# Hybrid step: state-space layer, gated short convolution, RMS norms

A Trainium2 kernel in raw Bass, and a series of changes to it. Each change is traced through the code, then its result is given.

The sync engine streams weight chunks into the two slots of `raw`; the scalar engine rounds each chunk into `whi` and the Pool engine stores the remainder in `wlo`, each with four slots. The tensor engine projects the activations with these pairs into PSUM bank pairs, and in the state-space layer the scalar engine evacuates them and applies tanh, exp and square. There the loop runs over four groups, and for each group the vector engine does the convolutions, the gating factors and the state recurrences, while Pool weighs, gates and sums squares. An output projection, a short-convolution layer over 16 channel tiles, a second output projection and a final norm follow. All order between engines comes from counted semaphores, many with an initial credit, such as `pool.sem_inc(lo_done, SLOT)` and `pool.sem_inc(sqs_done, 1)`.

## The inputs

The reference program's inputs, by name, type and shape:

~~~text
x_prompt: float32 [1, 512, 1024]
x_sample: float32 [8, 1, 1024]
state_ssm: float32 [1, 8, 32, 64, 128]
state_ssm_conv: float32 [1, 8, 3, 3072]
state_sconv: float32 [1, 8, 2, 2048]
norm_w: float32 [2, 1024]
final_norm_w: float32 [1024]
ssd_w_in: float32 [1, 1024, 5152]
ssd_conv_w: float32 [1, 4, 3072]
ssd_conv_b: float32 [1, 3072]
ssd_dt_bias: float32 [1, 32]
ssd_A_log: float32 [1, 32]
ssd_D: float32 [1, 32]
ssd_norm_w: float32 [1, 2048]
ssd_w_out: float32 [1, 2048, 1024]
sc_w_in: float32 [1, 1024, 8192]
sc_conv_w: float32 [1, 3, 2048]
sc_w_out: float32 [1, 2048, 1024]
~~~

## The kernel

This version passes the check below. Parts that the changes do not touch are left out, as marked.

~~~python
from contextlib import ExitStack
import concourse.bass as bass
from concourse import mybir
F32 = mybir.dt.float32
F32R = mybir.dt.float32r
ALU = mybir.AluOpType
ACT = mybir.ActivationFunctionType
AX = mybir.AxisListType.X
ds = bass.ds
P = 128
D = 1024
SEQ = 512
NB = 8
T = SEQ + NB
TH = T // 2
KT = D // P
DI = 2048
HEADS, HD, GROUPS, NS = 32, 64, 4, 128
Q = 128
NC = SEQ // Q
XBC = DI + 2 * GROUPS * NS
TILES = DI // P
STEPS = TILES // GROUPS
CT_TILES = XBC // P
EPS = 1e-5
TAPS0, TAPS1 = 4, 3
RAW, SLOT = 2, 4
# ... lines 28 to 33 left out
ORDER = ["B", "C", "x0", "x1", "z0", "x2", "z1", "x3", "z2", "z3"]
CONVED = ["B", "C", "x0", "x1", "x2", "x3"]
# ... lines 36 to 38 left out
CHUNKS = OUT1 + 16
def hybrid_step(nc, ins, outs):
    x_prompt, x_sample = ins["x_prompt"], ins["x_sample"]
    with ExitStack() as ctx:
        def sb(name, shape, dt=F32):
            return ctx.enter_context(nc.sbuf_tensor(name, shape, dt))
        def sem(name):
            return ctx.enter_context(nc.semaphore(name))
        bank = [ctx.enter_context(nc.psum_tensor(f"bank{i}", [P, 512], F32)) for i in range(8)]
# ... lines 48 to 58 left out
        BT = sb("BT", [P, CONV0])
        CT = sb("CT", [P, CONV0])
# ... lines 61 to 116 left out
        SMN = 4 + 2 * NB
# ... lines 118 to 122 left out
        def cw0(k, t):
            return colA[:, ds(k * CT_TILES + t, 1)]
        def cb0(t):
            return colA[:, ds(TAPS0 * CT_TILES + t, 1)]
        n0 = TAPS0 * CT_TILES + CT_TILES
        n1, nf, ng, c1 = 0, KT, 2 * KT, 2 * KT + TILES
        a_dram = nc.dram_tensor("a_rows", [HEADS, SEQ], F32, kind="Internal").ap()
        sm_dram = nc.dram_tensor("small_rows", [HEADS, 4 + 2 * NB], F32, kind="Internal").ap()
        bc_dram = nc.dram_tensor("bc_rows", [GROUPS, NB, 2 * NS], F32, kind="Internal").ap()
# ... lines 132 to 170 left out
        zt_done, sz_done, gate_done, sq_done, sqs_done = (sem(n) for n in ("zt_done", "sz_done", "gate_done", "sq_done", "sqs_done"))
        tail_t, tail_c, tail_st = sem("tail_t"), sem("tail_c"), sem("tail_st")
        stat_mm, rs_sqrt, rs_done, ys_done = sem("stat_mm"), sem("rs_sqrt"), sem("rs_done"), sem("ys_done")
        y_hi, y_lo = sem("y_hi"), sem("y_lo")
        out_mm, out_evac, evac_a = sem("out_mm"), sem("out_evac"), sem("evac_a")
        u_done, cg_free, xin_free, z_free, bg_free = (sem(n) for n in ("u_done", "cg_free", "xin_free", "z_free", "bg_free"))
        cs1_done, tail1_done, tap1, sl_done, slr_done, c2_done = (sem(n) for n in ("cs1_done", "tail1_done", "tap1", "sl_done", "slr_done", "c2_done"))
        wf_done, fin_tr, fin_ev, col_sq, col_rms, col_rcp, y_st = (sem(n) for n in ("wf_done", "fin_tr", "fin_ev", "col_sq", "col_rms", "col_rcp", "y_st"))
        direct_st = sem("direct_st")
        turnstile, turnstile_p = sem("turnstile"), sem("turnstile_p")
        block = ctx.enter_context(nc.Block())
        def dec4(row):
            return row[:, DEC0:DEC0 + NB * TAPS0].rearrange("p (b k) -> p b k", k=TAPS0)
        def dec_conv(row):
            return row[:, DEC0:CONV0:TAPS0]
        def group_half(G, gg):
            return 2 * G + gg
        @block.sync
        def _(sp):
            def load(n, i, src):
                slot = i % RAW
                count = sp.snap(n + (1 + SLOT - RAW))
                sp.wait_ge(hi_done, count)
                sp.sem_inc(turnstile, 1)
                sp.wait_ge(lo_done, count)
                sp.sem_inc(turnstile, 1)
                k = src.shape[1]
                sp.dma_start(raw[:, slot, :].rearrange("p (k n) -> p k n", k=k), src).then_inc(raw_in[slot], 16)
            for t in range(4):
                sp.dma_start(x_nat[t], x_prompt[0, t * P:(t + 1) * P, :]).then_inc(x_in[t], 16)
            sp.dma_start(dwr[:, :, :], w_in0[:, :, DI + XBC:DI + XBC + HEADS]).then_inc(dtw_in, 16)
            with sp.Fori(0, GROUPS // 2) as G:
                for gg in range(2):
                    g = group_half(G, gg)
                    for m, what in enumerate(ORDER):
                        if what == "B":
                            col = g * NS + 2 * DI
                        elif what == "C":
                            col = g * NS + (2 * DI + GROUPS * NS)
                        else:
                            col = g * (STEPS * P) + (int(what[1]) * P + (DI if what[0] == "x" else 0))
                        i = gg * 10 + m
                        load(G * 20 + i, i, w_in0[:, :, ds(sp.snap(col), P)])
            def load_out(base, w):
                with sp.Fori(0, 2) as half:
                    for c in range(8):
                        load(half * 8 + (base + c), c, w[:, 2 * c:2 * c + 2, ds(sp.snap(half * 512), 512)])
            load_out(OUT0, w_out0)
            with sp.Fori(0, TILES) as j:
                for m, part in enumerate((1, 2, 0, 3)):
                    load(j * 4 + (IN1 + m), m, w_in1[:, :, ds(sp.snap(j * P + part * DI), P)])
            load_out(OUT1, w_out1)
            sp.dma_start(outs["new_ssm_conv_s"][0, :, 0:PRE0 - 1, :], ins["state_ssm_conv"][0, :, 1:PRE0, :]).then_inc(direct_st, 16)
            sp.dma_start(outs["new_sconv_s"][0, :, 0:PRE1 - 1, :], ins["state_sconv"][0, :, 1:PRE1, :]).then_inc(direct_st, 16)
            sp.wait_ge(tail_c, 1)
            cp = outs["new_ssm_conv_p"][0, 0].rearrange("r (t c) -> (r t) c", c=P)
            csv = outs["new_ssm_conv_s"][0, :, PRE0 - 1, :].rearrange("b (t c) -> b t c", c=P)
            sp.dma_start(cp, tb0[0:72, 0, :]).then_inc(tail_st, 16)
            sp.dma_start(csv[0], tb0[72:96, 0, :]).then_inc(tail_st, 16)
            for b in range(1, NB):
                i, o = (b + 3) // 4, (b + 3) % 4 * CT_TILES
                sp.dma_start(csv[b], tb0[o:o + CT_TILES, i, :]).then_inc(tail_st, 16)
            sp.wait_ge(tail_c, 2)
            sp.dma_start(outs["new_sconv_p"][0, 0].rearrange("r (t c) -> (r t) c", c=P), tb1[0:32, 0, :]).then_inc(tail_st, 16)
            ssv = outs["new_sconv_s"][0, :, PRE1 - 1, :].rearrange("b (t c) -> b t c", c=P)
            for b in range(NB):
                i, o = (b + 2) // 5, (b + 2) % 5 * TILES
                sp.dma_start(ssv[b], tb1[o:o + TILES, i, :]).then_inc(tail_st, 16)
            for t in range(5):
                sp.wait_ge(fin_ev, t + 1)
                sp.wait_ge(evac_a, t + 1)
                if t < 4:
                    sp.dma_start(outs["y_prompt"][0, t * P:(t + 1) * P, :], x_nat[t]).then_inc(y_st, 16)
                else:
                    sp.dma_start(outs["y_sample"][:, 0, :], x_nat[4]).then_inc(y_st, 16)
            sp.wait_ge(y_st, 5 * 16)
            sp.wait_ge(tail_st, 18 * 16)
            sp.wait_ge(direct_st, 2 * 16)
        @block.gpsimd
        def _(pool):
            pool.memset(ident[:, :], 0.0).then_inc(consts, 1)
            pool.memset(mask[:, :], 1.0).then_inc(consts, 1)
            pool.wait_ge(consts, 2)
            pool.affine_select(out=ident[:, :], in_=ident[:, :], compare_op=ALU.not_equal, fill=1.0, base=0,
                               pattern=[[-1, P]], channel_multiplier=1).then_inc(consts, 1)
            pool.affine_select(out=mask[:, :], in_=mask[:, :], compare_op=ALU.is_ge, fill=0.0, base=0,
                               pattern=[[1, Q]], channel_multiplier=-1).then_inc(consts, 1)
            pool.memset(ones[:, :], 1.0).then_inc(consts, 1)
            pool.memset(eps[:, :], EPS).then_inc(consts, 1)
            pool.memset(ext[:, :, 0:PRE0], 0.0).then_inc(consts, 1)
            pool.memset(sqs[:, :, :], 0.0).then_inc(consts, 1)
            pool.sem_inc(lo_done, SLOT)
            pool.sem_inc(sqs_done, 1)
            def low(n, slot, turn):
                pool.wait_ge(hi_done, n + (1 + SLOT))
                pool.wait_ge(raw_in[slot % RAW], turn)
                pool.tensor_tensor(wlo[:, slot, :], raw[:, slot % RAW, :], whi[:, slot, :].bitcast(F32), ALU.subtract).then_inc(lo_done, 1)
            pool.wait_ge(dtw_hi, 1)
            pool.tensor_tensor(dwl[:, :, :], dwr[:, :, :], dwh[:, :, :].bitcast(F32), ALU.subtract).then_inc(dtw_lo, 1)
            for n in range(SLOT):
                if n == SLOT - 1:
                    pool.wait_ge(dt_mm, 1)
                low(n, n, (n // RAW + 1) * 16)
            with pool.Fori(0, GROUPS // 2) as G:
                for gg in range(2):
                    g = group_half(G, gg)
                    def next_low(m):
                        i = gg * 10 + m
                        pool.wait_ge(proj_done, G * 20 + (i + 1))
                        low(G * 20 + (i + SLOT), i % SLOT, G * 160 + ((i + SLOT) // RAW + 1) * 16)
                    def weigh(q):
                        pool.wait_ge(xd_done, g * 4 + (q + 1))
                        scale = dte[:, :, ds(g * 8 + 2 * q, 2)].unsqueeze(3).broadcast_to([P, NC, 2, HD])
                        pool.sem_inc(turnstile_p, 1)
                        pool.tensor_tensor(xdd[:, :, :].rearrange("p c (h d) -> p c h d", h=2),
                                           xd[:, :, :].rearrange("p c (h d) -> p c h d", h=2), scale, ALU.mult).then_inc(xdd_done, 1)
                    def inject(q):
                        pool.wait_ge(dtx_done, g * 4 + (q + 1))
                        if q == 0:
                            pool.wait_ge(bcbc_in, g * 16 + 16)
                        pool.tensor_tensor(tdec[:, :, :], bcbc[:, :, 0, :], dtx[:, :].unsqueeze(2).broadcast_to([P, NB, NS]),
                                           ALU.mult).then_inc(t1_done, 1)
                    def read_out(q):
                        pool.wait_ge(st_new, g * 4 + (q + 1))
                        pool.tensor_tensor(tdec[:, :, :], st[:, q % 2, :].rearrange("p (b n) -> p b n", n=NS),
                                           bcbc[:, :, 1, :], ALU.mult).then_inc(t2_done, 1)
                    def gate(q):
                        pool.wait_ge(sz_done, g * 4 + (q + 2))
                        pool.wait_ge(y_done, g * 4 + (q + 1))
                        pool.wait_ge(ydec_done, g * 4 + (q + 1))
                        yt = ybuf[:, ds(g * 4 + q, 1), :].squeeze(1)
                        pool.sem_inc(turnstile_p, 1)
                        pool.tensor_tensor(yt, yt, zh[:, q % 2, :], ALU.mult).then_inc(gate_done, 1)
                    def add_squares(q):
                        pool.wait_ge(sq_done, g * 4 + (q + 1))
                        if q > 0:
                            pool.wait_ge(sqs_done, g * 4 + (q + 1))
                        ss = sqs[:, ds(g, 1), :].squeeze(1)
                        pool.sem_inc(turnstile_p, 1)
                        pool.tensor_tensor(ss, ss, sqb[:, :], ALU.add).then_inc(sqs_done, 1)
                    if gg == 0:
                        pass
                    for m in range(4):
                        next_low(m)
                    weigh(0)
                    next_low(4)
                    inject(0)
                    next_low(5)
# ... lines 319 to 340 left out
            with pool.Fori(0, 2) as half:
                for c in range(8):
                    pool.wait_ge(proj_done, half * 8 + (OUT0 + c + 1))
                    low(half * 8 + (OUT0 + c + SLOT), c % SLOT, half * 64 + ((OUT0 + c + SLOT) // RAW + 1) * 16)
            for k in range(KT):
                pool.wait_ge(sq_done, TILES + k + 1)
                if k == 0:
                    pool.wait_ge(ys_done, TILES)
                    pool.tensor_copy(sqs[:, 0, :], sqb[:, :]).then_inc(sqs_done, 1)
                else:
                    pool.wait_ge(sqs_done, TILES + k + 1)
                    pool.tensor_tensor(sqs[:, 0, :], sqs[:, 0, :], sqb[:, :], ALU.add).then_inc(sqs_done, 1)
            with pool.Fori(0, TILES) as j:
                for m in range(4):
                    pool.wait_ge(proj_done, j * 4 + (IN1 + m + 1))
                    low(j * 4 + (IN1 + m + SLOT), m, j * 32 + ((IN1 + m + SLOT) // RAW + 1) * 16)
            for n in range(OUT1, CHUNKS - SLOT):
                pool.wait_ge(proj_done, n + 1)
                low(n + SLOT, n % SLOT, ((n + SLOT) // RAW + 1) * 16)
        @block.scalar
        def _(act):
# ... lines 362 to 382 left out
            def high(n, slot, turn):
                act.wait_ge(raw_in[slot % RAW], turn)
                act.activation(whi[:, slot, :], raw[:, slot % RAW, :], ACT.Copy).then_inc(hi_done, 1)
            for t in range(5):
                rows = P if t < 4 else NB
# ... lines 388 to 390 left out
                act.activation(sqj[0:rows, :], x_nat[t], ACT.Square, accum_out=ssq[0:rows, t:t + 1]).then_inc(ssq_done, 1)
            act.wait_ge(consts, 8)
            act.wait_ge(ssq_done, 5)
            act.activation(ssq[:, 0:4], ssq[:, 0:4], ACT.Sqrt, scale=1.0 / D, bias=eps[:, 0:1]).then_inc(rms_done, 1)
            act.activation(ssq[0:NB, 4:5], ssq[0:NB, 4:5], ACT.Sqrt, scale=1.0 / D, bias=eps[0:NB, 0:1]).then_inc(rms_done, 1)
            act.wait_ge(dtw_in, 16)
            act.activation(dwh[:, :, :], dwr[:, :, :], ACT.Copy).then_inc(dtw_hi, 1)
            for k in range(KT):
# ... lines 399 to 441 left out
            with act.Fori(0, GROUPS // 2) as G:
                for gg in range(2):
                    g = group_half(G, gg)
                    def split_next(m):
                        i = gg * 10 + m
                        high(G * 20 + (i + SLOT), i % SLOT, G * 160 + ((i + SLOT) // RAW + 1) * 16)
                    def evac_conv(m, tile):
                        i = gg * 10 + m
                        e = CONVED.index(ORDER[m])
                        b0, b1 = bank[2 * (m % 2)], bank[2 * (m % 2) + 1]
                        row = ext[:, e % 2, :]
                        act.wait_ge(proj_done, G * 20 + (i + 1))
                        act.activation(row[:, PRE0:PRE0 + TH], b0[:, 0:TH], ACT.Copy)
                        act.activation(row[:, PRE0 + TH:PRE0 + SEQ], b1[:, 0:SEQ - TH], ACT.Copy)
                        act.activation(dec4(row)[:, :, PRE0], b1[:, SEQ - TH:TH], ACT.Copy)
                        act.activation(tail0[:, :, ds(tile, 1)].squeeze(2), b1[:, SEQ - TH - PRE0:TH], ACT.Copy)
                        act.activation(dec4(row)[:, :, 0:PRE0], cst0[:, ds(tile, 1), :, :].squeeze(1), ACT.Copy).then_inc(proj_free, 1)
                        split_next(m)
                    def tanh_conv(e):
                        act.wait_ge(conv_done, g * 6 + (e + 1))
                        act.wait_ge(silu_done, g * 6 + (e + 1))
                        act.activation(thx[:, :], acc[:, :], ACT.Tanh).then_inc(tanh_done, 1)
                    def evac_z(m, q):
                        i = gg * 10 + m
                        b0, b1 = bank[2 * (m % 2)], bank[2 * (m % 2) + 1]
                        act.wait_ge(proj_done, G * 20 + (i + 1))
                        act.activation(zh[:, q % 2, 0:TH], b0[:, 0:TH], ACT.Copy, scale=0.5)
                        act.activation(zh[:, q % 2, TH:T], b1[:, 0:TH], ACT.Copy, scale=0.5).then_inc(proj_free, 1)
                        split_next(m)
                        act.wait_ge(proj_free, G * 20 + (i + 1 + 2))
                        act.wait_ge(sz_done, g * 4 + (q + 1))
                        act.activation(th[:, :], zh[:, q % 2, :], ACT.Tanh).then_inc(zt_done, 1)
                    def load_abc(q):
                        act.wait_ge(ech_done, g * 4 + (q + 1))
                        act.dma_start(abc[:, :, :], a_dram[ds(g * 8 + 2 * q, 2), :].partition_broadcast(P)).then_inc(abc_in, 16)
# ... lines 477 to 486 left out
                    def decay_channels(q):
                        act.wait_ge(yo_done, g * 4 + (q + 1))
                        act.activation(ech[0:HD, :], abc[0:HD, 0, :], ACT.Exp)
                        act.activation(ech[HD:P, :], abc[HD:P, 1, :], ACT.Exp).then_inc(ech_done, 1)
                    def final_state(q):
                        act.wait_ge(fin_t, g * 4 + (q + 1))
                        act.wait_ge(fin_st, g * 64 + 16 * (q + 1))
                        act.activation(finb[:, :], bank[5][:, 0:NS], ACT.Copy).then_inc(fin_done, 1)
                        act.wait_ge(fin_done, g * 4 + (q + 2))
                        act.dma_start(fin_out[ds(g * 512 + q * P, P), :], finb[:, :]).then_inc(fin_st, 16)
                    def load_state(q):
                        act.wait_ge(st_st[q % 2], g * 32 + 16 * (q // 2 + 1))
                        act.dma_start(st[:, q % 2, :].rearrange("p (b n) -> p b n", n=NS),
                                      st_in[ds(g * 512 + q * P, P), :, :]).then_inc(st_ld[q % 2], 16)
                    def store_state(q):
                        act.wait_ge(st_new, g * 4 + (q + 1))
                        act.dma_start(st_out[ds(g * 512 + q * P, P), :, :],
                                      st[:, q % 2, :].rearrange("p (b n) -> p b n", n=NS)).then_inc(st_st[q % 2], 16)
                    def squares(q):
                        act.wait_ge(gate_done, g * 4 + (q + 1))
                        act.wait_ge(sqs_done, g * 4 + (q + 1))
                        act.activation(sqb[:, :], ybuf[:, ds(g * 4 + q, 1), :].squeeze(1), ACT.Square).then_inc(sq_done, 1)
                    load_abc(0)
                    evac_conv(0, g + TILES)
                    load_state(0)
                    tanh_conv(0)
                    evac_conv(1, g + (TILES + GROUPS))
                    load_state(1)
                    tanh_conv(1)
                    decay(0)
                    decay_channels(0)
                    load_abc(1)
                    evac_conv(2, g * 4)
                    tanh_conv(2)
                    act.wait_ge(tb_done, g + 1)
                    act.activation(Bs[:, :, :].rearrange("p c n -> p (c n)"), bank[4][:, :], ACT.Copy).then_inc(bs_done, 1)
                    evac_conv(3, g * 4 + 1)
                    act.wait_ge(bcd_done, g + 1)
                    act.dma_start(bc_dram[ds(g, 1), :, :].squeeze(0), bcd[:, :, :].rearrange("b a n -> b (a n)")).then_inc(bcd_out, 16)
                    tanh_conv(3)
                    evac_z(4, 0)
                    act.wait_ge(bcd_out, g * 16 + 32)
                    act.dma_start(bcbc[:, :, :, :].rearrange("p b a n -> p b (a n)"),
                                  bc_dram[ds(g, 1), :, :].squeeze(0).partition_broadcast(P)).then_inc(bcbc_in, 16)
                    decay(1)
                    evac_conv(5, g * 4 + 2)
                    tanh_conv(4)
                    final_state(0)
                    store_state(0)
                    decay_channels(1)
# ... lines 537 to 562 left out
            for g in range(GROUPS):
# ... lines 564 to 566 left out
                act.activation(sqs[:, g, TH:T], b[:, 0:TH], ACT.Sqrt, scale=1.0 / 512, bias=eps[:, 0:1]).then_inc(rs_sqrt, 1)
            def out_phase(base, layer):
                def y_high(r):
                    if layer == 0 and r < TILES:
                        act.wait_ge(ys_done, r + 1)
                    if layer == 1 and r < TILES:
                        act.wait_ge(bg_free, r + 2)
                    act.wait_ge(proj_done, base if r < 8 else base + (r - 8) // 2 + 1)
                    act.activation(hhi[:, r % 8, :], ybuf[:, r % TILES, :], ACT.Copy).then_inc(y_hi, 1)
                for r in range(8):
                    y_high(r)
                for c in range(16):
                    act.wait_ge(proj_done, base + c + 1)
                    n = base + c + SLOT
                    if n < CHUNKS:
                        high(n, n % SLOT, (n // RAW + 1) * 16)
                    if 2 * c + 8 < 32:
                        y_high(2 * c + 8)
                        y_high(2 * c + 9)
            out_phase(OUT0, 0)
            for k in range(KT):
                act.wait_ge(out_evac, 4 + k + 1)
                act.activation(hhi[:, k, :], xT[:, k, :], ACT.Copy, scale=colB[:, n1 + k:n1 + k + 1]).then_inc(h_hi, 1)
                act.wait_ge(sqs_done, TILES + k + 1)
                act.activation(sqb[:, :], xT[:, k, :], ACT.Square).then_inc(sq_done, 1)
            act.wait_ge(stat_mm, GROUPS + 1)
            act.activation(sqs[:, 1, 0:TH], bank[6][:, 0:TH], ACT.Sqrt, scale=1.0 / D, bias=eps[:, 0:1])
            act.activation(sqs[:, 1, TH:T], bank[7][:, 0:TH], ACT.Sqrt, scale=1.0 / D, bias=eps[:, 0:1]).then_inc(rs_sqrt, 1)
            with act.Fori(0, TILES) as j:
                for m in range(4):
                    act.wait_ge(proj_done, j * 4 + (IN1 + m + 1))
                    high(j * 4 + (IN1 + m + SLOT), m, j * 32 + ((IN1 + m + SLOT) // RAW + 1) * 16)
                act.wait_ge(z_free, j + 2)
# ... lines 600 to 604 left out
            for k in range(KT):
                act.wait_ge(out_evac, 12 + k + 1)
                if k > 0:
                    act.wait_ge(sqs_done, TILES + KT + 1)
                    act.wait_ge(ydec_done, TILES + k)
                act.activation(sqb[:, :], xT[:, k, :], ACT.Square).then_inc(sq_done, 1)
# ... lines 611 to 623 left out
        def _(dve):
# ... lines 625 to 634 left out
            dve.wait_ge(rcp_done, 2)
            dve.wait_ge(consts, 8)
            for t in range(4):
                dve.tensor_scalar(xdd[:, t, :], ident[:, :], ssq[:, t:t + 1], None, ALU.mult).then_inc(diag_done, 1)
# ... lines 639 to 690 left out
            for half, lo in ((0, 0), (1, HD)):
# ... lines 692 to 694 left out
                dve.tensor_copy(dcch[rows, :, :], by[:, :, 4 + NB:4 + 2 * NB]).then_inc(dt_v, 1)
                dve.tensor_copy(dch[rows, :], dbc[rows, :].rearrange("p (j h) -> p j h", h=2)[:, :, half]).then_inc(dt_v, 1)
            dve.wait_ge(dt_v, 24)
            dve.wait_ge(dt_s, 9)
            with dve.Fori(0, GROUPS // 2) as G:
                for gg in range(2):
                    g = group_half(G, gg)
                    def conv(m, tile):
                        i = gg * 10 + m
                        e = CONVED.index(ORDER[m])
                        row = ext[:, e % 2, :]
                        dve.wait_ge(proj_free, G * 20 + (i + 3))
                        dve.wait_ge(silu_done, g * 6 + (e + 1))
                        dve.tensor_scalar(acc[:, :], row[:, 0:CONV0], cw0(0, tile), cb0(tile), ALU.mult, ALU.add).then_inc(tap, 1)
                        for k in range(1, TAPS0):
                            dve.wait_ge(tap, g * 18 + (3 * e + k))
                            t = dve.scalar_tensor_tensor(acc[:, :], row[:, k:k + CONV0], cw0(k, tile), acc[:, :], ALU.mult, ALU.add)
                            t.then_inc(tap if k < 3 else conv_done, 1)
                    def silu(e, dst):
                        dve.wait_ge(tanh_done, g * 6 + (e + 1))
                        dve.wait_ge(conv_done, g * 6 + (e + 1))
                        dve.scalar_tensor_tensor(dst, thx[:, :], 1.0, acc[:, :], ALU.add, ALU.mult).then_inc(silu_done, 1)
                    def weigh_dt(q):
                        dve.wait_ge(t_done, g * 4 + (q + 1))
                        scale = dtcol[:, :, ds(g * 8 + 2 * q, 2)].unsqueeze(3).broadcast_to([P, NC, 2, HD])
                        dve.tensor_tensor(xd[:, :, :].rearrange("p c (h d) -> p c h d", h=2),
                                          bank[4][:, :].rearrange("p (c h d) -> p c h d", c=NC, h=2), scale, ALU.mult).then_inc(xd_done, 1)
                    def causal(q):
                        dve.wait_ge(e_done, g * 4 + (q + 1))
                        if q == 0:
                            dve.wait_ge(cbm_done, g + 1)
                        cbm = CBm[:, :, :].rearrange("p c l -> p (c l)").unsqueeze(1).broadcast_to([P, 2, SEQ])
                        dve.tensor_tensor(em[:, :, :], em[:, :, :], cbm, ALU.mult).then_inc(m_done, 1)
                    def recur(q):
                        dve.wait_ge(s_done, g * 4 + (q + 1))
                        dve.tensor_copy(hs[:, 0, :], bank[5][:, 0:P]).then_inc(rec, 1)
                        for c in range(1, NC):
                            dve.wait_ge(rec, g * 28 + (7 * q + 2 * c - 1))
                            for h in range(2):
                                dve.scalar_tensor_tensor(hs[:, c, h * HD:(h + 1) * HD], hs[:, c - 1, h * HD:(h + 1) * HD],
                                                         cdbc[:, c, ds(g * 8 + (2 * q + h), 1)],
                                                         bank[5][:, c * P + h * HD:c * P + (h + 1) * HD],
                                                         ALU.mult, ALU.add).then_inc(rec, 1)
                    def skip(q):
                        dve.wait_ge(sd_done, g * 4 + (q + 2))
                        yt = ybuf[:, ds(g * 4 + q, 1), :].squeeze(1)
                        d = dch[:, ds(g * 4 + q, 1)]
                        dve.scalar_tensor_tensor(yt[:, 0:SEQ], xs[:, q % 2, 0:SEQ], d, bank[6][:, :], ALU.mult, ALU.add).then_inc(yd_done, 1)
                        dve.tensor_scalar(yt[:, SEQ:T], dec_conv(xs[:, q % 2, :]), d, None, ALU.mult).then_inc(yd_done, 1)
                    def add_earlier(q):
                        dve.wait_ge(o_done, g * 4 + (q + 1))
                        dve.wait_ge(ech_done, g * 4 + (q + 2))
                        dve.tensor_tensor(yob[:, :], bank[7][:, Q:SEQ], ech[:, Q:SEQ], ALU.mult).then_inc(yo_done, 1)
                        dve.wait_ge(yo_done, g * 4 + (q + 2))
                        dve.wait_ge(yd_done, g * 8 + (2 * q + 3))
                        yt = ybuf[:, ds(g * 4 + q, 1), :].squeeze(1)
                        dve.tensor_tensor(yt[:, Q:SEQ], yt[:, Q:SEQ], yob[:, :], ALU.add).then_inc(y_done, 1)
                    def sample_decay(q):
                        dve.tensor_tensor(dtx[:, :], dec_conv(xs[:, q % 2, :]), dtch[:, ds(g * 4 + q, 1), :].squeeze(1),
                                          ALU.mult).then_inc(dtx_done, 1)
                        dve.wait_ge(st_ld[q % 2], g * 32 + 16 * (q // 2 + 1))
                        s = st[:, q % 2, :].rearrange("p (b n) -> p b n", n=NS)
                        dve.tensor_tensor(s, s, dcch[:, ds(g * 4 + q, 1), :].squeeze(1).unsqueeze(2).broadcast_to([P, NB, NS]),
                                          ALU.mult).then_inc(dh_done, 1)
                    def sample_add(q):
                        dve.wait_ge(t1_done, g * 4 + (q + 1))
                        dve.wait_ge(dh_done, g * 4 + (q + 1))
                        dve.tensor_tensor(st[:, q % 2, :], st[:, q % 2, :], tdf, ALU.add).then_inc(st_new, 1)
                    def sample_out(q):
                        dve.wait_ge(t2_done, g * 4 + (q + 1))
                        dve.tensor_reduce(yr[:, :], tdec[:, :, :], AX, ALU.add).then_inc(yr_done, 1)
                        dve.wait_ge(yr_done, g * 4 + (q + 1))
                        yt = ybuf[:, ds(g * 4 + q, 1), :].squeeze(1)[:, SEQ:T]
                        dve.tensor_tensor(yt, yt, yr[:, :], ALU.add).then_inc(ydec_done, 1)
                    def silu_z(q):
                        dve.wait_ge(zt_done, g * 4 + (q + 1))
                        dve.scalar_tensor_tensor(zh[:, q % 2, :], th[:, :], 1.0, zh[:, q % 2, :], ALU.add, ALU.mult).then_inc(sz_done, 1)
# ... lines 772 to 790 left out
                    skip(0)
                    conv(5, g * 4 + 2)
                    sample_add(0)
                    silu(4, xs[:, 0, :])
                    weigh_dt(1)
                    causal(1)
                    add_earlier(0)
                    sample_out(0)
                    sample_decay(1)
                    silu_z(1)
                    recur(1)
                    skip(1)
                    conv(7, g * 4 + 3)
                    sample_add(1)
                    silu(5, xs[:, 1, :])
                    weigh_dt(2)
                    causal(2)
                    add_earlier(1)
                    sample_out(1)
                    sample_decay(2)
                    silu_z(2)
                    recur(2)
                    skip(2)
                    weigh_dt(3)
                    sample_add(2)
                    causal(3)
                    silu_z(3)
                    add_earlier(2)
                    sample_out(2)
                    sample_decay(3)
                    recur(3)
                    skip(3)
                    add_earlier(3)
                    sample_add(3)
                    sample_out(3)
            for g in range(GROUPS):
                dve.wait_ge(rs_sqrt, g + 1)
                dve.reciprocal(sqs[:, g, :], sqs[:, g, :]).then_inc(rs_done, 1)
            def out_phase(base, layer):
                def scale(r):
                    dve.wait_ge(rs_done, r // STEPS + 1)
                    dve.wait_ge(gate_done, TILES)
                    dve.scalar_tensor_tensor(ybuf[:, r, :], ybuf[:, r, :], colB[:, ng + r:ng + r + 1], sqs[:, r // STEPS, :],
                                             ALU.mult, ALU.mult).then_inc(ys_done, 1)
                if layer == 0:
                    scale(0)
                for r in range(2 * TILES):
                    if layer == 0 and r + 1 < TILES:
                        scale(r + 1)
                    dve.wait_ge(y_hi, layer * 32 + r + 1)
                    if layer == 0 and r < TILES:
                        dve.wait_ge(ys_done, r + 1)
                    if layer == 1 and r < TILES:
                        dve.wait_ge(bg_free, r + 2)
                    dve.wait_ge(proj_done, base if r < 8 else base + (r - 8) // 2 + 1)
                    dve.tensor_tensor(hlo[:, r % 8, :], ybuf[:, r % TILES, :], hhi[:, r % 8, :].bitcast(F32), ALU.subtract).then_inc(y_lo, 1)
                    if r == TILES + 7:
                        residual(base, layer, 0)
                residual(base, layer, 1)
            def residual(base, layer, half):
                for i in range(4):
                    if i < 3:
                        dve.wait_ge(out_mm, 6 * layer + 3 * half + i + 1)
                    else:
                        dve.wait_ge(proj_done, base + 8 * (half + 1))
                    k = 4 * half + i
                    dve.tensor_tensor(xT[:, k, 0:TH], xT[:, k, 0:TH], bank[2 * i][:, 0:TH], ALU.add)
                    dve.tensor_tensor(xT[:, k, TH:T], xT[:, k, TH:T], bank[2 * i + 1][:, 0:TH], ALU.add).then_inc(out_evac, 1)
            out_phase(OUT0, 0)
            for k in range(KT):
                dve.wait_ge(h_hi, KT + k + 1)
                dve.wait_ge(out_evac, 4 + k + 1)
                dve.scalar_tensor_tensor(hlo[:, k, :], xT[:, k, :], colB[:, n1 + k:n1 + k + 1], hhi[:, k, :].bitcast(F32),
                                         ALU.mult, ALU.subtract).then_inc(h_lo, 1)
# ... lines 865 to 871 left out
            with dve.Fori(0, TILES // 2) as J:
                for jj in range(2):
# ... lines 874 to 876 left out
                    u, zr, cv, c2 = zh[:, 0, :], zh[:, 1, :], acc[:, 0:CONV1], thx[:, 0:T]
                    dve.wait_ge(proj_done, j * 4 + (IN1 + 1))
                    dve.tensor_tensor(u[:, 0:TH], bank[0][:, 0:TH], r2[:, 0:TH], ALU.mult).then_inc(u_done, 1)
                    dve.tensor_tensor(u[:, TH:T], bank[1][:, 0:TH], r2[:, TH:T], ALU.mult).then_inc(cg_free, 1)
                    dve.tensor_copy(dec[:, :, 0:PRE1], cst1[:, ds(j, 1), :, :].squeeze(1)).then_inc(cs1_done, 1)
                    dve.wait_ge(proj_done, j * 4 + (IN1 + 2))
                    dve.wait_ge(cg_free, j + 2)
                    dve.tensor_tensor(row[:, PRE1:PRE1 + TH], bank[2][:, 0:TH], u[:, 0:TH], ALU.mult)
# ... lines 885 to 890 left out
                    for k in range(1, TAPS1):
                        dve.wait_ge(tap1, j * 3 + k)
                        dve.scalar_tensor_tensor(cv, row[:, k:k + CONV1], colB[:, ds(j + (c1 + k * TILES), 1)], cv,
                                                 ALU.mult, ALU.add).then_inc(tap1, 1)
                    dve.wait_ge(proj_done, j * 4 + (IN1 + 4))
                    dve.tensor_tensor(zr[:, 0:TH], bank[6][:, 0:TH], r1[:, 0:TH], ALU.mult)
                    dve.tensor_tensor(zr[:, TH:T], bank[7][:, 0:TH], r1[:, TH:T], ALU.mult).then_inc(z_free, 1)
# ... lines 898 to 927 left out
        def _(pe):
            pe.sem_inc(sd_done, 1)
            def transpose(dst, src):
                n = src.shape[0]
                return pe.matmul(dst, src, ident[0:n, 0:n], is_transpose=True, start=True, stop=True)
            pe.wait_ge(consts, 8)
            pe.wait_ge(par_in, 160)
            transpose(bank[7][:, 0:P], rowsA[:, :])
# ... lines 936 to 972 left out
            def project(n, slot, b0, b1):
                pe.wait_ge(hi_done, n + (SLOT + 1))
                pe.wait_ge(lo_done, n + (SLOT + 1))
                for k in range(KT):
                    for i, (w, h) in enumerate(((whi, hhi), (whi, hlo), (wlo, hhi))):
                        for b, cols in ((b0, slice(0, TH)), (b1, slice(TH, T))):
                            mm = pe.matmul(b[:, 0:TH], w[:, slot, k * P:(k + 1) * P], h[:, k, cols],
                                           start=(k == 0 and i == 0), stop=(k == KT - 1 and i == 2))
                mm.then_inc(proj_done, 1)
            def columns():
                pe.wait_ge(dt_v, 17)
                for c in range(NC):
                    transpose(bank[7][:, c * HEADS:(c + 1) * HEADS], aT[:, c * Q:(c + 1) * Q])
                for c in range(NC):
                    mm = transpose(bank[7][:, P + c * HEADS:P + (c + 1) * HEADS], dtT[:, c * Q:(c + 1) * Q])
                mm.then_inc(col_t, 1)
# ... lines 989 to 992 left out
                    def proj(m):
                        i = gg * 10 + m
                        pe.wait_ge(proj_free, G * 20 + (i + 1))
                        if m == 0 and gg == 0:
                            pe.wait_ge(cs_c, 3)
                        project(G * 20 + i, i % SLOT, bank[2 * (m % 2)], bank[2 * (m % 2) + 1])
# ... lines 999 to 1011 left out
                    def turn(q):
                        pe.wait_ge(silu_done, g * 6 + (q + 4))
                        if q == 0:
                            pe.wait_ge(bs_done, g + 1)
                        for c in range(NC):
                            mm = transpose(bank[4][:, c * Q:(c + 1) * Q], xs[:, q % 2, c * Q:(c + 1) * Q])
                        mm.then_inc(t_done, 1)
# ... lines 1019 to 1075 left out
            for g in range(GROUPS):
                pe.wait_ge(sqs_done, STEPS * (g + 1) + 1)
                if g == 3:
                    pe.wait_ge(tail_c, 1)
# ... lines 1080 to 1082 left out
            def out_phase(base, layer):
                with pe.Fori(0, 2) as half:
                    for c in range(8):
                        pe.wait_ge(hi_done, half * 8 + (base + c + SLOT + 1))
                        pe.wait_ge(lo_done, half * 8 + (base + c + SLOT + 1))
                        pe.wait_ge(y_hi, half * 16 + (32 * layer + 2 * c + 2))
                        pe.wait_ge(y_lo, half * 16 + (32 * layer + 2 * c + 2))
                        for i in range(4):
                            if c == 0:
                                pe.wait_ge(out_evac, half * 4 + (8 * layer + i + 1))
                            for kk in range(2):
                                r = (2 * c + kk) % 8
                                for v, (w, h) in enumerate(((whi, hhi), (whi, hlo), (wlo, hhi))):
                                    for hb in range(2):
                                        mm = pe.matmul(bank[2 * i + hb][:, 0:TH],
                                                       w[:, c % SLOT, kk * 512 + i * P:kk * 512 + (i + 1) * P],
                                                       h[:, r, hb * TH:(hb + 1) * TH],
                                                       start=(c == 0 and kk == 0 and v == 0),
                                                       stop=(c == 7 and kk == 1 and v == 2))
                            if c == 7 and i < 3:
                                mm.then_inc(out_mm, 1)
                        mm.then_inc(proj_done, 1)
            pe.wait_ge(rs_done, GROUPS)
            out_phase(OUT0, 0)
            def block1(j, first=False):
                def part(m):
                    project(j * 4 + (IN1 + m), m, bank[2 * m], bank[2 * m + 1])
                pe.wait_ge(cg_free, j + 1)
                part(0)
                pe.wait_ge(xin_free, j + 1)
                part(1)
                pe.wait_ge(bg_free, j + 1)
                part(2)
                if first:
                    pe.wait_ge(sqs_done, TILES + KT + 1)
                    for half in range(2):
                        mm = pe.matmul(bank[6 + half][:, 0:TH], ones[:, :], sqs[:, 0, half * TH:(half + 1) * TH], start=True, stop=True)
                    mm.then_inc(stat_mm, 1)
                    pe.wait_ge(rs_sqrt, GROUPS + 1)
                pe.wait_ge(z_free, j + 1)
                part(3)
# ... lines 1124 to 1139 left out
            def back(t):
                for k in range(KT):
                    rows, cols = (P, slice(t * P, (t + 1) * P)) if t < 4 else (NB, slice(SEQ, T))
                    mm = transpose(bank[(2 * t + k // 4) % 8][0:rows, k % 4 * P:(k % 4 + 1) * P], xT[:, k, cols])
                mm.then_inc(fin_tr, 1)
# ... lines 1145 to 1156 left out
_INS = ["x_prompt", "x_sample", "state_ssm", "state_ssm_conv", "state_sconv", "norm_w", "final_norm_w", "ssd_w_in",
        "ssd_conv_w", "ssd_conv_b", "ssd_dt_bias", "ssd_A_log", "ssd_D", "ssd_norm_w", "ssd_w_out", "sc_w_in",
        "sc_conv_w", "sc_w_out"]
_OUTS = {"y_prompt": (1, SEQ, D), "y_sample": (NB, 1, D), "new_ssm_p": (1, 1, HEADS, HD, NS),
         "new_ssm_conv_p": (1, 1, PRE0, XBC), "new_sconv_p": (1, 1, PRE1, DI), "new_ssm_s": (1, NB, HEADS, HD, NS),
         "new_ssm_conv_s": (1, NB, PRE0, XBC), "new_sconv_s": (1, NB, PRE1, DI)}
def kernel(**inputs):
# ... lines 1164 to 1168 left out
    ins = {n: nc.dram_tensor(f"in_{n}", arrays[f"in_{n}"].shape, F32, kind="ExternalInput").ap() for n in _INS}
    outs = {n: nc.dram_tensor(f"out_{n}", s, F32, kind="ExternalOutput").ap() for n, s in _OUTS.items()}
# ... lines 1171 to 1174 left out
~~~

## The check

Each version is built for the chip and then run in the instruction-level simulator with its race detector on. The run must end, and the outputs must be finite and agree with the reference within bounds. A version can fail by a data race (a PSUM bank conflict among them), a semaphore race, a deadlock, NaN or inf, wrong values, a read of memory that it has not written, or a refusal by the build. The simulator fills memory that was never written with NaN and refuses most reads of bytes that still belong to an earlier tile.

## Change 1, to the kernel above

~~~diff
--- before.py
+++ after.py
@@ -496,6 +496,8 @@
                         act.dma_start(fin_out[ds(g * 512 + q * P, P), :], finb[:, :]).then_inc(fin_st, 16)
                     def load_state(q):
                         act.wait_ge(st_st[q % 2], g * 32 + 16 * (q // 2 + 1))
+                        if q >= 2:
+                            act.wait_ge(t2_done, g * 4 + (q - 1))
                         act.dma_start(st[:, q % 2, :].rearrange("p (b n) -> p b n", n=NS),
                                       st_in[ds(g * 512 + q * P, P), :, :]).then_inc(st_ld[q % 2], 16)
                     def store_state(q):
@@ -518,13 +520,12 @@
                     load_abc(1)
                     evac_conv(2, g * 4)
                     tanh_conv(2)
+                    evac_conv(3, g * 4 + 1)
                     act.wait_ge(tb_done, g + 1)
                     act.activation(Bs[:, :, :].rearrange("p c n -> p (c n)"), bank[4][:, :], ACT.Copy).then_inc(bs_done, 1)
-                    evac_conv(3, g * 4 + 1)
                     act.wait_ge(bcd_done, g + 1)
                     act.dma_start(bc_dram[ds(g, 1), :, :].squeeze(0), bcd[:, :, :].rearrange("b a n -> b (a n)")).then_inc(bcd_out, 16)
                     tanh_conv(3)
-                    evac_z(4, 0)
                     act.wait_ge(bcd_out, g * 16 + 32)
                     act.dma_start(bcbc[:, :, :, :].rearrange("p b a n -> p b (a n)"),
                                   bc_dram[ds(g, 1), :, :].squeeze(0).partition_broadcast(P)).then_inc(bcbc_in, 16)
~~~

The change adds a `t2_done` wait to `load_state` for `q >= 2`, moves `evac_conv(3, g * 4 + 1)` ahead of the `Bs` copy, and drops the call `evac_z(4, 0)`. Two things are to be checked: whether the count of `t2_done` awaited in `load_state` covers the last read of the `st` slot being refilled, and whether every projected chunk still gets the evacuation that raises `proj_free` and `hi_done`.

`read_out(q)` on Pool reads `st[:, q % 2, :]` and raises `t2_done` to `g * 4 + (q + 1)`. The slot that `load_state(q)` refills was last read there for `q - 2`, which gives `g * 4 + (q - 1)`, the count awaited. The `st_st` wait covers the store. This place holds.

`ORDER[4]` is `"z0"`, and `evac_z(4, 0)` was its evacuation. With it go one `proj_free`, the `high` of chunk 8 and the group's first `zt_done`. The scalar engine goes on through `evac_conv(5, g * 4 + 2)` to `tanh_conv(4)`, which in group 0 waits for `conv_done >= 5`.

Convolutions e = 0 to 3 give 4; the fifth is `conv(5, g * 4 + 2)`. The `sz_done` targets grow by four per group, and from `skip(0)` on only `silu_z(1)` to `silu_z(3)` are called, so `silu_z(0)` stands ahead of `skip(0)` and of that convolution. It waits for `zt_done >= 1`, whose next source is an `evac_z` behind `tanh_conv(4)`. With `zt_done` at 0 and `conv_done` at 4 the two engines wait on each other. The unsplit chunk 8 is a further fault and no part of this cycle.

Verdict: it deadlocks.

Result: the version deadlocked.

~~~text
DeadlockException: Deadlock detected!
simulate(): machine quiescent with 21 timeline(s) still parked — deadlock:
  Core 0: DVE waits for ACT, ACT waits for DVE.
  The program has branches, so an instruction said to be still to come may never run.
  Core 0: DVE is stuck at I-3380 (TensorScalarPtr, kernel.py:772): zt_done (Sem182) is 0 and must be >= 1. ACT I-1742 (Activation, kernel.py:473) would add 1, but comes 21 instructions after I-1698, where ACT is stuck; 5 more instructions would add to it.
  Core 0: ACT is stuck at I-1698 (EventSemaphore, just before kernel.py:463): conv_done (Sem142) is 4 and must be >= 5. DVE I-3176 (TensorScalarPtr, kernel.py:712) adds 1 on each pass of its loop, and DVE is stuck in that loop at I-3380; 11 more instructions would add to it.
  Core 0: SP is stuck at I-196 (EventSemaphore, just before kernel
~~~

## Change 2, to the kernel above

~~~diff
--- before.py
+++ after.py
@@ -177,7 +177,6 @@
         cs1_done, tail1_done, tap1, sl_done, slr_done, c2_done = (sem(n) for n in ("cs1_done", "tail1_done", "tap1", "sl_done", "slr_done", "c2_done"))
         wf_done, fin_tr, fin_ev, col_sq, col_rms, col_rcp, y_st = (sem(n) for n in ("wf_done", "fin_tr", "fin_ev", "col_sq", "col_rms", "col_rcp", "y_st"))
         direct_st = sem("direct_st")
-        turnstile, turnstile_p = sem("turnstile"), sem("turnstile_p")
         block = ctx.enter_context(nc.Block())
         def dec4(row):
             return row[:, DEC0:DEC0 + NB * TAPS0].rearrange("p (b k) -> p b k", k=TAPS0)
@@ -191,9 +190,8 @@
                 slot = i % RAW
                 count = sp.snap(n + (1 + SLOT - RAW))
                 sp.wait_ge(hi_done, count)
-                sp.sem_inc(turnstile, 1)
                 sp.wait_ge(lo_done, count)
-                sp.sem_inc(turnstile, 1)
+                sp.wait_ge(dtw_in, 16)
                 k = src.shape[1]
                 sp.dma_start(raw[:, slot, :].rearrange("p (k n) -> p k n", k=k), src).then_inc(raw_in[slot], 16)
             for t in range(4):
@@ -281,7 +279,7 @@
                     def weigh(q):
                         pool.wait_ge(xd_done, g * 4 + (q + 1))
                         scale = dte[:, :, ds(g * 8 + 2 * q, 2)].unsqueeze(3).broadcast_to([P, NC, 2, HD])
-                        pool.sem_inc(turnstile_p, 1)
+                        pool.wait_ge(consts, 8)
                         pool.tensor_tensor(xdd[:, :, :].rearrange("p c (h d) -> p c h d", h=2),
                                            xd[:, :, :].rearrange("p c (h d) -> p c h d", h=2), scale, ALU.mult).then_inc(xdd_done, 1)
                     def inject(q):
@@ -299,14 +297,14 @@
                         pool.wait_ge(y_done, g * 4 + (q + 1))
                         pool.wait_ge(ydec_done, g * 4 + (q + 1))
                         yt = ybuf[:, ds(g * 4 + q, 1), :].squeeze(1)
-                        pool.sem_inc(turnstile_p, 1)
+                        pool.wait_ge(consts, 8)
                         pool.tensor_tensor(yt, yt, zh[:, q % 2, :], ALU.mult).then_inc(gate_done, 1)
                     def add_squares(q):
                         pool.wait_ge(sq_done, g * 4 + (q + 1))
                         if q > 0:
                             pool.wait_ge(sqs_done, g * 4 + (q + 1))
                         ss = sqs[:, ds(g, 1), :].squeeze(1)
-                        pool.sem_inc(turnstile_p, 1)
+                        pool.wait_ge(consts, 8)
                         pool.tensor_tensor(ss, ss, sqb[:, :], ALU.add).then_inc(sqs_done, 1)
                     if gg == 0:
                         pass
~~~

The change deletes the semaphores `turnstile` and `turnstile_p`, putting a `dtw_in` wait in `load` and `consts` waits in `weigh`, `gate` and `add_squares` where increments stood. Two things are to be checked: whether `dtw_in` reaches 16 and `consts` reaches 8 without depending on anything behind the new waits, and whether refills of `raw` stay ordered after the reads counted by `hi_done` and `lo_done`.

The sync engine issues the four `x_nat` loads and then the `dwr` load with `.then_inc(dtw_in, 16)`, all without a wait and all before the first `load`. `dtw_in` therefore reaches 16 once that transfer lands, whatever the rest of the kernel does, and stays there. On Pool, `consts` is raised by two memsets, two `affine_select` calls and four more memsets (`ones`, `eps`, `ext`, `sqs`), which is 8. They stand ahead of the group loop, and the only wait among them, `consts >= 2`, needs just the first two. The new waits in `weigh`, `gate` and `add_squares` are met without help from anything behind them.

In `load`, `count` is n + 3 and both waits on it still precede the DMA. With the credit of 4 that means chunks 0 to n - 2 have been split; for n = 10 it is 13, so chunk 8, the last user of slot 0, has been read by both `high` and `low`. The deleted semaphores appear in no printed wait, and the Pool instructions keep their waits on `xd_done`, `sz_done`, `y_done`, `ydec_done` and `sq_done`.

Verdict: it passes the check.

Result: the version passed the check.

## Change 3, to the kernel above

~~~diff
--- before.py
+++ after.py
@@ -797,24 +797,22 @@
                     add_earlier(0)
                     sample_out(0)
                     sample_decay(1)
-                    silu_z(1)
                     recur(1)
                     skip(1)
-                    conv(7, g * 4 + 3)
-                    sample_add(1)
                     silu(5, xs[:, 1, :])
                     weigh_dt(2)
+                    sample_add(1)
                     causal(2)
+                    silu_z(0)
                     add_earlier(1)
                     sample_out(1)
                     sample_decay(2)
-                    silu_z(2)
                     recur(2)
                     skip(2)
                     weigh_dt(3)
                     sample_add(2)
                     causal(3)
-                    silu_z(3)
+                    silu_z(1)
                     add_earlier(2)
                     sample_out(2)
                     sample_decay(3)
~~~

The change reorders the vector engine's per-group schedule, dropping `conv(7, g * 4 + 3)`, moving `sample_add(1)` after `weigh_dt(2)`, and replacing the listed `silu_z(1)`, `silu_z(2)` and `silu_z(3)` with later `silu_z(0)` and `silu_z(1)`. Two things are to be checked: whether `silu_z` runs once per `q` on the matching `zh` slot, and whether `conv_done` reaches the count `silu(5, xs[:, 1, :])` awaits.

The printed schedule called `silu_z(1)`, `silu_z(2)` and `silu_z(3)`, each working on `zh[:, q % 2, :]`. Now it calls `silu_z(0)` and `silu_z(1)` after `silu(5, xs[:, 1, :])`, and nothing handles q = 2 or q = 3. So `silu_z` no longer runs once for each `q`. That is a fault, but the vector engine stops before it gets to either of these calls.

`conv_done` rises once per `conv`, and `CONVED` has six entries. `ORDER[7]` is `"x3"`, entry 5, so the dropped `conv(7, g * 4 + 3)` was the sixth. In group 0 `conv_done` stops at 5 after `conv(5, g * 4 + 2)`.

`silu(5, ...)` first waits for `tanh_done >= 6`. `tanh_conv(e)` on the scalar engine adds one, after waiting for `conv_done >= g * 6 + (e + 1)`. With 5 convolutions only e = 0 to 4 get through, so `tanh_done` is 5 and `tanh_conv(5)` waits for `conv_done >= 6`. The next `conv` on the vector engine belongs to the following group, behind the `silu(5, ...)` that is waiting. Vector waits for scalar and scalar for vector, and the run stops there.

Verdict: it deadlocks.

Result: the version deadlocked.

~~~text
DeadlockException: Deadlock detected!
simulate(): machine quiescent with 5 timeline(s) still parked — deadlock:
  Core 0: DVE waits for ACT, ACT waits for DVE.
  The program has branches, so an instruction said to be still to come may never run.
  Core 0: DVE is stuck at I-3638 (EventSemaphore, just before kernel.py:716): tanh_done (Sem143) is 5 and must be >= 6. ACT I-1434 (Activation, kernel.py:463) adds 1 on each pass of its loop, and ACT is stuck in that loop at I-1846; 11 more instructions would add to it.
  Core 0: ACT is stuck at I-1846 (EventSemaphore, just before kernel.py:463): conv_done (Sem142) is 5 and must be >= 6. DVE I-3192 (TensorScalarPtr, kernel.py:711) adds 1 on each pass of its loop, and DVE is stuck in that loop at I-3638; 9 more instructions would add to it.
[cut]
~~~

## Change 4, on top of change 2

~~~diff
--- before.py
+++ after.py
@@ -843,14 +843,11 @@
                     dve.wait_ge(proj_done, base if r < 8 else base + (r - 8) // 2 + 1)
                     dve.tensor_tensor(hlo[:, r % 8, :], ybuf[:, r % TILES, :], hhi[:, r % 8, :].bitcast(F32), ALU.subtract).then_inc(y_lo, 1)
                     if r == TILES + 7:
-                        residual(base, layer, 0)
-                residual(base, layer, 1)
-            def residual(base, layer, half):
+                        residual(layer, 0)
+                residual(layer, 1)
+            def residual(layer, half):
                 for i in range(4):
-                    if i < 3:
-                        dve.wait_ge(out_mm, 6 * layer + 3 * half + i + 1)
-                    else:
-                        dve.wait_ge(proj_done, base + 8 * (half + 1))
+                    dve.wait_ge(out_mm, 8 * layer + 4 * half + i + 1)
                     k = 4 * half + i
                     dve.tensor_tensor(xT[:, k, 0:TH], xT[:, k, 0:TH], bank[2 * i][:, 0:TH], ALU.add)
                     dve.tensor_tensor(xT[:, k, TH:T], xT[:, k, TH:T], bank[2 * i + 1][:, 0:TH], ALU.add).then_inc(out_evac, 1)
@@ -1097,9 +1094,12 @@
                                                        h[:, r, hb * TH:(hb + 1) * TH],
                                                        start=(c == 0 and kk == 0 and v == 0),
                                                        stop=(c == 7 and kk == 1 and v == 2))
-                            if c == 7 and i < 3:
+                            if c == 7:
                                 mm.then_inc(out_mm, 1)
-                        mm.then_inc(proj_done, 1)
+                        if c == 7:
+                            pe.sem_inc(proj_done, 1)
+                        else:
+                            mm.then_inc(proj_done, 1)
             pe.wait_ge(rs_done, GROUPS)
             out_phase(OUT0, 0)
             def block1(j, first=False):
~~~

The change counts all four row tiles of each half in `out_mm`, makes `residual` wait on it alone, and raises `proj_done` for `c == 7` by `pe.sem_inc`. Two things are to be checked: whether `8 * layer + 4 * half + i + 1` matches the matmul that completes each bank pair, and whether `proj_done` at `c == 7` rises only after the matmuls finish reading `whi`, `wlo`, `hhi` and `hlo`.

Each half now raises `out_mm` four times, so a half starts at `8 * layer + 4 * half` and `i + 1` more marks tile i. The increment sits on the last matmul into `bank[2 * i + 1]`; matmuls complete in program order, so `bank[2 * i]` is finished too. `residual` reads complete sums.

`pe.sem_inc(proj_done, 1)` is a sequencer instruction. The Trainium skill's page "PSUM — Partial Sum Buffer" states that such an increment waits only until earlier instructions are dispatched, not complete. In the first half, `c == 7` needs `hi_done >= base + 12` and `y_hi >= 16`, which the scalar engine supplies in its trip c = 3, behind `proj_done >= base + 4`. Nothing orders the bare increment after its next wait, `proj_done >= base + 5`.

Either the last matmul of `c == 4` or the bare increment can meet that wait. In the second case `high` can overwrite `whi` slot 0 while `c == 4` reads it: a semaphore race. The count `base + 8` is also unsafe, since matmuls of `c == 7` may still be reading slot 3, but the race exists as soon as the increment is made.

Verdict: it fails with a semaphore race.

Result: the version failed with a semaphore race.

~~~text
SemaphoreRace: PE (I-7366) increments semaphore 114:proj_done from 47 to 48 and is not ordered after Activation (I-2666)'s wait for it >= 45, which can be met by PE (I-7197) (incremented it to 45) and also by this update: on hardware the wait may pass after either.
~~~

## Change 5, to the kernel above

~~~diff
--- before.py
+++ after.py
@@ -193,7 +193,6 @@
                 sp.wait_ge(hi_done, count)
                 sp.sem_inc(turnstile, 1)
                 sp.wait_ge(lo_done, count)
-                sp.sem_inc(turnstile, 1)
                 k = src.shape[1]
                 sp.dma_start(raw[:, slot, :].rearrange("p (k n) -> p k n", k=k), src).then_inc(raw_in[slot], 16)
             for t in range(4):
@@ -218,7 +217,7 @@
             load_out(OUT0, w_out0)
             with sp.Fori(0, TILES) as j:
                 for m, part in enumerate((1, 2, 0, 3)):
-                    load(j * 4 + (IN1 + m), m, w_in1[:, :, ds(sp.snap(j * P + part * DI), P)])
+                    load(j * 4 + (IN1 + m), m, w_in1[:, :, ds(j * P + part * DI, P)])
             load_out(OUT1, w_out1)
             sp.dma_start(outs["new_ssm_conv_s"][0, :, 0:PRE0 - 1, :], ins["state_ssm_conv"][0, :, 1:PRE0, :]).then_inc(direct_st, 16)
             sp.dma_start(outs["new_sconv_s"][0, :, 0:PRE1 - 1, :], ins["state_sconv"][0, :, 1:PRE1, :]).then_inc(direct_st, 16)
@@ -281,7 +280,6 @@
                     def weigh(q):
                         pool.wait_ge(xd_done, g * 4 + (q + 1))
                         scale = dte[:, :, ds(g * 8 + 2 * q, 2)].unsqueeze(3).broadcast_to([P, NC, 2, HD])
-                        pool.sem_inc(turnstile_p, 1)
                         pool.tensor_tensor(xdd[:, :, :].rearrange("p c (h d) -> p c h d", h=2),
                                            xd[:, :, :].rearrange("p c (h d) -> p c h d", h=2), scale, ALU.mult).then_inc(xdd_done, 1)
                     def inject(q):
@@ -299,7 +297,6 @@
                         pool.wait_ge(y_done, g * 4 + (q + 1))
                         pool.wait_ge(ydec_done, g * 4 + (q + 1))
                         yt = ybuf[:, ds(g * 4 + q, 1), :].squeeze(1)
-                        pool.sem_inc(turnstile_p, 1)
                         pool.tensor_tensor(yt, yt, zh[:, q % 2, :], ALU.mult).then_inc(gate_done, 1)
                     def add_squares(q):
                         pool.wait_ge(sq_done, g * 4 + (q + 1))
~~~

The change removes the second `turnstile` increment in `load`, the `turnstile_p` increments in `weigh` and `gate`, and the `sp.snap` around the `w_in1` column offset. Two things are to be checked: whether `j * P + part * DI` reaches the DMA with the right value in every iteration, and whether the operations in `load`, `weigh` and `gate` stay ordered by their remaining waits.

`j` counts 0 to 15 and `part` is one of 1, 2, 0, 3. The offset `j * P + part * DI` is at most 15 * 128 + 3 * 2048 = 8064, and its 128 columns end at 8192, four blocks of `DI`. Within a trip nothing rewrites `j`, and the expression is used in the same trip's `load`. The scalar engine passes offsets to its DMAs in the same form, as in `st_in[ds(g * 512 + q * P, P), :, :]`. Each DMA gets its own columns.

In `load` the waits for `hi_done` and `lo_done` at n + 3 both remain ahead of the DMA; beyond the credit of 4 they count chunks 0 to n - 2, the last of which used the same `raw` slot. `weigh(q)` reads `xd` behind `xd_done >= g * 4 + (q + 1)`, raised by the `weigh_dt` multiply that writes it. `gate(q)` keeps `sz_done`, `y_done` and `ydec_done`, raised by the instructions that finish `zh` and the two parts of `ybuf`. The removed lines only added to `turnstile` and `turnstile_p`, which no printed wait names, so no order depended on them.

Verdict: it passes the check.

Result: the version passed the check.

## Change 6, on top of change 5

~~~diff
--- before.py
+++ after.py
@@ -259,7 +259,6 @@
             pool.memset(ext[:, :, 0:PRE0], 0.0).then_inc(consts, 1)
             pool.memset(sqs[:, :, :], 0.0).then_inc(consts, 1)
             pool.sem_inc(lo_done, SLOT)
-            pool.sem_inc(sqs_done, 1)
             def low(n, slot, turn):
                 pool.wait_ge(hi_done, n + (1 + SLOT))
                 pool.wait_ge(raw_in[slot % RAW], turn)
@@ -297,6 +296,7 @@
                         pool.wait_ge(y_done, g * 4 + (q + 1))
                         pool.wait_ge(ydec_done, g * 4 + (q + 1))
                         yt = ybuf[:, ds(g * 4 + q, 1), :].squeeze(1)
+                        pool.sem_inc(turnstile_p, 1)
                         pool.tensor_tensor(yt, yt, zh[:, q % 2, :], ALU.mult).then_inc(gate_done, 1)
                     def add_squares(q):
                         pool.wait_ge(sq_done, g * 4 + (q + 1))
~~~

The change removes the initial `pool.sem_inc(sqs_done, 1)` and restores a `turnstile_p` increment before the multiply in `gate`. Two things are to be checked: whether the `gate` multiply on `ybuf` stays ordered after `sz_done`, `y_done` and `ydec_done`, and whether every count of `sqs_done` awaited in `squares`, `add_squares` and later code can be reached by the increments that remain.

`gate(q)` waits for `sz_done`, `y_done` and `ydec_done`, then increments `turnstile_p`, then multiplies. The three waits still stand ahead of the multiply in Pool's stream, and no printed line waits on `turnstile_p`. The restored increment is harmless.

`sqs_done` started at 1 in the version it starts from; now it starts at 0. Inside the group loop only the add in `add_squares` raises it. `squares(0)` in group 0, on the scalar engine, waits for `gate_done >= 1` and then `sqs_done >= 1`. That first increment must come from `add_squares(0)`, which waits for `sq_done >= 1`, raised only after the activation inside `squares(0)`.

So the scalar engine stops at `sqs_done` 0. Pool stops in turn, either at a `low` whose `hi_done` count needs a `high` behind `squares(0)`, or at `sq_done` in `add_squares(0)`; both semaphores are fed only by the stopped engine. Pool's later increments, after the loop, lie behind this point. The totals agree: the tensor engine's last group wait asks for 4 * 4 + 1 = 17, and sixteen adds give 16. The two engines wait on each other for good.

Verdict: it deadlocks.

Result: the version deadlocked.

~~~text
DeadlockException: Deadlock detected!
simulate(): machine quiescent with 21 timeline(s) still parked — deadlock:
  Core 0: ACT waits for PL, PL waits for ACT.
  The program has branches, so an instruction said to be still to come may never run.
  Core 0: ACT is stuck at I-8459 (FusedRegOps, just before kernel.py:505): sqs_done (Sem186) is 0 and must be >= 1. PL I-689 (TensorTensor, kernel.py:307) would add 1, but comes 4 instructions after I-684, where PL is stuck; 15 more instructions would add to it.
  Core 0: PL is stuck at I-684 (RegisterAlu, just before kernel.py:265): hi_done (Sem112) is 14 and must be >= 15. ACT I-1366 (Activation, kernel.py:382) adds 1 on each pass of its loop, and ACT is stuck in that loop at I-8459; 51 more instructions would add to it.
  Core 0: DVE is stuck at I-3515 (TensorScalarPtr, kernel.py:768): zt_do
~~~
